# Final output stage: how the residual-add blocks given to GpSimd are divided, and the sync queue's schedule for storing them

A Trainium2 kernel in raw Bass, reviewed for correctness before it was run.

## The reference

~~~python
import jax, jax.numpy as jnp
from jax import lax
import numpy as np
D_MODEL = 2048
BATCH = 1
SEQ = 256
DEPTH = 1
DEC_BATCH = 8
DEC_SEQ = 1
PAST_LEN = 2048
PAGE_SIZE = 128
D_POOL = D_MODEL // 2
POOL_WINDOWS = (2, 4, 8, 16)
POOL_GROUPS = len(POOL_WINDOWS)
POOL_GROUP_DIM = D_POOL // POOL_GROUPS
POOL_BUF = max(POOL_WINDOWS) - 1
N_HEADS = 8
HEAD_DK = D_MODEL // 16
HEAD_DV = D_MODEL // 8
D_QK = N_HEADS * HEAD_DK
D_V = N_HEADS * HEAD_DV
CHUNK = 128
ROPE_BASE = 10000.0
EPS = 1e-6
D_IN = 2 * D_POOL + 2 * D_QK + 2 * D_V
SPLITS = (D_POOL, 2 * D_POOL, 2 * D_POOL + D_QK, 2 * D_POOL + 2 * D_QK, 2 * D_POOL + 2 * D_QK + D_V)
kernel_name = 'pool_retention_gated_hybrid_step'
def rmsnorm(x, g):
    xf = x.astype(jnp.float32)
    xf = xf * lax.rsqrt(jnp.mean(xf * xf, axis=-1, keepdims=True) + EPS)
    return xf * g.astype(jnp.float32)
def rotary(x, start):
    T = x.shape[1]
    half = HEAD_DK // 2
    inv = ROPE_BASE ** (-jnp.arange(half, dtype=jnp.float32) / half)
    pos = start + jnp.arange(T, dtype=jnp.float32)
    ang = pos[:, None] * inv[None, :]
    cos = jnp.cos(ang)[None, :, None, :]
    sin = jnp.sin(ang)[None, :, None, :]
    x1, x2 = x[..., :half], x[..., half:]
    return jnp.concatenate([x1 * cos - x2 * sin, x1 * sin + x2 * cos], axis=-1)
def pool_mixer(xa, buf, start, pool_w, pool_scale):
    B, T, _ = xa.shape
    P = POOL_BUF
    ext = jnp.concatenate([buf.astype(jnp.float32), xa.astype(jnp.float32)], axis=1)
    cs = jnp.concatenate([jnp.zeros((B, 1, D_POOL), jnp.float32), jnp.cumsum(ext, axis=1)], axis=1)
    pos = start + jnp.arange(T)
    outs = []
    for g, w in enumerate(POOL_WINDOWS):
        sl = slice(g * POOL_GROUP_DIM, (g + 1) * POOL_GROUP_DIM)
        win = cs[:, P + 1:P + 1 + T, sl] - cs[:, P + 1 - w:P + 1 - w + T, sl]
        cnt = jnp.minimum(pos + 1, w).astype(jnp.float32)[None, :, None]
        outs.append(win / cnt - ext[:, P:, sl])
    pooled = jnp.stack(outs, axis=2)
    mixed = jnp.einsum('btgc,gcd->btgd', pooled, pool_w).reshape(B, T, D_POOL) * pool_scale
    return mixed, ext[:, -POOL_BUF:]
def retention(q, k, v, S0):
    B, H, T, _ = q.shape
    C = min(CHUNK, T)
    NC = T // C
    lg = jnp.log1p(-jnp.power(2.0, -5.0 - jnp.arange(N_HEADS, dtype=jnp.float32)))
    idx = jnp.arange(C, dtype=jnp.float32)
    diff = idx[:, None] - idx[None, :]
    dmask = jnp.where(diff[None] >= 0, jnp.exp(jnp.maximum(diff, 0.0)[None] * lg[:, None, None]), 0.0)
    q_dec = jnp.exp((idx + 1.0)[None, :] * lg[:, None])[..., None]
    k_dec = jnp.exp((C - 1.0 - idx)[None, :] * lg[:, None])[..., None]
    chunk_dec = jnp.exp(C * lg)[:, None, None]
    def to_chunks(a):
        return jnp.moveaxis(a.reshape(B, H, NC, C, a.shape[-1]), 2, 0)
    def step(S, inp):
        qc, kc, vc = inp
        scores = jnp.einsum('bhld,bhmd->bhlm', qc, kc) * dmask
        o = jnp.einsum('bhlm,bhmv->bhlv', scores, vc) + jnp.einsum('bhld,bhdv->bhlv', qc * q_dec, S)
        S = chunk_dec * S + jnp.einsum('bhld,bhlv->bhdv', kc * k_dec, vc)
        return S, o
    S, o = lax.scan(step, S0, (to_chunks(q), to_chunks(k), to_chunks(v)))
    o = jnp.moveaxis(o, 0, 2).reshape(B, H, T, HEAD_DV)
    return o, S
def mixer_layer(x, c, buf, S0, start, ada_w, ada_b, g_pre, g_post, w_in, pool_w, pool_scale,
                gn_g, w_a_proj, w_b_proj, w_merge, b_merge, w_out):
    B, T, _ = x.shape
    mod = jax.nn.silu(c.astype(jnp.float32)) @ ada_w + ada_b
    shift, scale, gate = jnp.split(mod, 3, axis=-1)
    h = rmsnorm(x, g_pre) * (1.0 + scale[:, None]) + shift[:, None]
    z = h @ w_in
    a_x, a_g, q, k, v, b_g = jnp.split(z, SPLITS, axis=-1)
    y_a, new_buf = pool_mixer(a_x, buf, start, pool_w, pool_scale)
    y_a = y_a * jax.nn.silu(a_g)
    q = rotary(q.reshape(B, T, N_HEADS, HEAD_DK), start)
    k = rotary(k.reshape(B, T, N_HEADS, HEAD_DK), start) * (HEAD_DK ** -0.5)
    v = v.reshape(B, T, N_HEADS, HEAD_DV)
    o, S = retention(q.transpose(0, 2, 1, 3), k.transpose(0, 2, 1, 3), v.transpose(0, 2, 1, 3),
                     S0.astype(jnp.float32))
    o = o.transpose(0, 2, 1, 3)
    mu = jnp.mean(o, axis=-1, keepdims=True)
    var = jnp.mean(jnp.square(o - mu), axis=-1, keepdims=True)
    o = (o - mu) * lax.rsqrt(var + EPS) * gn_g
    y_b = o.reshape(B, T, D_V) * jax.nn.silu(b_g)
    ya = y_a @ w_a_proj
    yb = y_b @ w_b_proj
    gates = jax.nn.sigmoid(h @ w_merge + b_merge)
    g_a, g_b = jnp.split(gates, 2, axis=-1)
    out = rmsnorm((g_a * ya + g_b * yb) @ w_out, g_post)
    y = x.astype(jnp.float32) + gate[:, None] * out
    return y.astype(x.dtype), new_buf.astype(buf.dtype), S.astype(S0.dtype)
def setup_inputs(seed: int = 0) -> dict:
    key = jax.random.key(seed)
    ks = jax.random.split(key, 20)
    f32 = jnp.float32
    nrm = lambda k, shape, s: jax.random.normal(k, shape, f32) * s
    D = D_MODEL
    return {
        'x_prompt': nrm(ks[0], (BATCH, SEQ, D), 1.0),
        'x_sample': nrm(ks[1], (DEC_BATCH, DEC_SEQ, D), 1.0),
        'state_pool': nrm(ks[2], (DEPTH, DEC_BATCH, POOL_BUF, D_POOL), 1.0),
        'state_ret': nrm(ks[3], (DEPTH, DEC_BATCH, N_HEADS, HEAD_DK, HEAD_DV), 0.5),
        'c_prompt': nrm(ks[4], (BATCH, D), 1.0),
        'c_sample': nrm(ks[5], (DEC_BATCH, D), 1.0),
        'ada_w': nrm(ks[6], (DEPTH, D, 3 * D), 0.5 * D ** -0.5),
        'ada_b': nrm(ks[7], (DEPTH, 3 * D), 0.02),
        'g_pre': 1.0 + nrm(ks[8], (DEPTH, D), 0.02),
        'g_post': 1.0 + nrm(ks[9], (DEPTH, D), 0.02),
        'w_in': nrm(ks[10], (DEPTH, D, D_IN), D ** -0.5),
        'pool_w': nrm(ks[11], (DEPTH, POOL_GROUPS, POOL_GROUP_DIM, POOL_GROUP_DIM), POOL_GROUP_DIM ** -0.5),
        'pool_scale': 1.0 + nrm(ks[12], (DEPTH, D_POOL), 0.02),
        'gn_g': 1.0 + nrm(ks[13], (DEPTH, N_HEADS, HEAD_DV), 0.02),
        'w_a_proj': nrm(ks[14], (DEPTH, D_POOL, D), D_POOL ** -0.5),
        'w_b_proj': nrm(ks[15], (DEPTH, D_V, D), D_V ** -0.5),
        'w_merge': nrm(ks[16], (DEPTH, D, 2 * D), D ** -0.5),
        'b_merge': nrm(ks[17], (DEPTH, 2 * D), 0.02),
        'w_out': nrm(ks[18], (DEPTH, D, D), D ** -0.5),
    }
def reference(x_prompt, x_sample, state_pool, state_ret, c_prompt, c_sample, ada_w, ada_b, g_pre, g_post,
              w_in, pool_w, pool_scale, gn_g, w_a_proj, w_b_proj, w_merge, b_merge, w_out):
    xp, xs = x_prompt, x_sample
    pool_p, ret_p, pool_s, ret_s = [], [], [], []
    for l in range(DEPTH):
        params = (ada_w[l], ada_b[l], g_pre[l], g_post[l], w_in[l], pool_w[l], pool_scale[l], gn_g[l],
                  w_a_proj[l], w_b_proj[l], w_merge[l], b_merge[l], w_out[l])
        buf0 = jnp.zeros((xp.shape[0], POOL_BUF, D_POOL), state_pool.dtype)
        S00 = jnp.zeros((xp.shape[0], N_HEADS, HEAD_DK, HEAD_DV), state_ret.dtype)
        xp, bp, sp = mixer_layer(xp, c_prompt, buf0, S00, 0, *params)
        xs, bs, ss = mixer_layer(xs, c_sample, state_pool[l], state_ret[l], PAST_LEN, *params)
        pool_p.append(bp)
        ret_p.append(sp)
        pool_s.append(bs)
        ret_s.append(ss)
    new_pool_prompt = jnp.stack(pool_p, axis=0)
    new_ret_prompt = jnp.stack(ret_p, axis=0)
    new_pool_sample = jnp.stack(pool_s, axis=0)
    new_ret_sample = jnp.stack(ret_s, axis=0)
    return (xp, xs, new_pool_prompt, new_ret_prompt, new_pool_sample, new_ret_sample)
_drawn_inputs = setup_inputs
def setup_inputs(seed=0):
    import zlib
    import numpy as np
    out = dict(_drawn_inputs(seed))
    spreads = {}
    factors = {'g_post': 8.0, 'pool_scale': 8.0, 'gn_g': 8.0, 'b_merge': 8.0}
    for name, (base, spread) in spreads.items():
        noise = np.random.default_rng([zlib.crc32(name.encode()), seed]).standard_normal(out[name].shape)
        drawn = base * np.exp(spread * noise) if base else spread * noise
        out[name] = __import__('jax').numpy.asarray(drawn.astype(out[name].dtype))
    for name, factor in factors.items():
        out[name] = (out[name] * factor).astype(out[name].dtype)
    return out
~~~

## The kernel before

This version passed the check below.

Parts that the change does not touch are left out, as marked.

~~~python
import numpy as np
import concourse.bass as bass
from concourse import mybir
from contextlib import ExitStack
D_MODEL = 2048
TP = 256
TS = 8
NT = TP + TS
KT = D_MODEL // 128
NC = 1 + TS
D_POOL = D_MODEL // 2
WINDOWS = (2, 4, 8, 16)
POOL_BUF = max(WINDOWS) - 1
H = 8
DK = D_MODEL // 16
DV = D_MODEL // 8
PAST_LEN = 2048
EPS = 1e-6
UNIT = KT * 128
AW = 256
V_GPRE, V_GPOST, V_ADAB, V_BMERGE, V_PSCALE = 0, 16, 32, 80, 112
V_N = 120
HC_KD0, HC_KD1, HC_GAMMA, HC_GN = TP, TP + 1, TP + 2, TP + 3
HC_N = TP + 5
Y_DVE, Y_POOL = ((0, 2), (2, 5), (5, 8), (8, 10), (10, 11)), ((11, 14), (14, 16))
U3_FIRST = 4
def outs(a, c, after_ya=False):
    i = 6 * a + c
    if not isinstance(a, int):
        return i + (9 if after_ya else 1)
    return i + 1 if i < 64 else (64 + 2 * (i - 63) if i < 72 else i + 9)
def build(nc, stream, ada0, ada1, xT, cT, vec, headc, trig, ident_in, sel_in, cnt_in, poolw, spool,
          sret, yT, npool_p, npool_s, nret_p, nret_s, v_dram):
    f32, f32r = mybir.dt.float32, mybir.dt.float32r
    ALU, ACT, AX = mybir.AluOpType, mybir.ActivationFunctionType, mybir.AxisListType
    ctx = ExitStack()
    with ctx:
        def sb(name, shape, dt=f32, stack=ctx):
            return stack.enter_context(nc.sbuf_tensor(name, shape, dt))
        def sem(name):
            return ctx.enter_context(nc.semaphore(name))
        with ExitStack() as start:
            unit3_lo = sb("unit3_lo", [128, UNIT], f32r, start)
        raw = sb("raw", [128, 3, UNIT])
        w_hi = sb("w_hi", [128, 3, UNIT], f32r)
        w_lo = sb("w_lo", [128, 2, UNIT], f32r)
        h_hi = sb("h_hi", [128, KT, NT], f32r)
        h_lo = sb("h_lo", [128, KT, NT], f32r)
        cpad = sb("cpad", [128, KT, 32])
        c_in = sb("c_in", [128, KT, NC])
        part = sb("part", [128, 2, AW])
        vecs = sb("vecs", [128, V_N])
        ident = sb("ident", [128, 128])
        ones = sb("ones", [128, 128])
        sel = sb("sel", [128, NC])
        eps_t = sb("eps_t", [128, 1])
        eps_sqrt = sb("eps_sqrt", [128, 1])
        mod_scale = sb("mod_scale", [128, 2, NC])
        mod_shift = sb("mod_shift", [128, 2, NC])
        gate_g = sb("gate_g", [128, KT, NC])
        with ExitStack() as start:
            unit4 = sb("unit4", [128, 2, UNIT], f32r, start)
        early = ExitStack()
        ada_ring = sb("ada_ring", [128, 4, UNIT], f32, early)
        x_t = sb("x_t", [128, KT, NT], f32, early)
        early.close()
        yb_hi = sb("yb_hi", [128, KT, NT], f32r)
        yb_lo = sb("yb_lo", [128, KT, NT], f32r)
        mid = ExitStack()
        ya_hi = sb("ya_hi", [128, KT // 2, NT], f32r, mid)
        ya_lo = sb("ya_lo", [128, KT // 2, NT], f32r, mid)
        work = sb("work", [128, 4, 16 + TP], f32, mid)
        qk_t = sb("qk_t", [128, 2, NT], f32, mid)
        v_t = sb("v_t", [128, 2, NT], f32, mid)
        scm = sb("scm", [128, 512], f32, mid)
        v_nat = sb("v_nat", [128, 512], f32, mid)
        v_cen = sb("v_cen", [128, 2, DV], f32, mid)
        v_sum = sb("v_sum", [128, 2], f32, mid)
        v_mean = sb("v_mean", [128, 2], f32, mid)
        os_sum = sb("os_sum", [128, 2], f32, mid)
        os_mean = sb("os_mean", [128, 2], f32, mid)
        kd = sb("kd", [128, 2, 128], f32, mid)
        with ExitStack() as start:
            unit2_lo = sb("unit2_lo", [128, UNIT], f32r, start)
        v_all = sb("v_all", [128, DV // 2, 2, TS], f32, mid)
        with ExitStack() as start:
            unit3_hi = sb("unit3_hi", [128, UNIT], f32r, start)
        s_t = sb("s_t", [128, TS, DV], f32, mid)
        sp_t = sb("sp_t", [128, DV], f32, mid)
        o_t = sb("o_t", [128, 2, NT], f32, mid)
        sq_t = sb("sq_t", [128, 2, NT], f32, mid)
        osum = sb("osum", [128, NT], f32, mid)
        osum_hi = sb("osum_hi", [128, NT], f32r, mid)
        osum_lo = sb("osum_lo", [128, NT], f32r, mid)
        ones_r = sb("ones_r", [128, 128], f32r, mid)
        rstd = sb("rstd", [128, NT], f32, mid)
        bg_t = sb("bg_t", [128, 2, NT], f32, mid)
        qpad = sb("qpad", [128, TS, 32], f32, mid)
        trig_t = sb("trig_t", [128, 2, NT], f32, mid)
        hc = sb("hc", [128, HC_N], f32, mid)
        gn_cur = sb("gn_cur", [128, 2], f32, mid)
        ext = sb("ext", [128, 2, 16 + TP], f32, mid)
        exts = sb("exts", [128, 2, TS, 16], f32, mid)
        sp_in = sb("sp_in", [128, 2, TS, POOL_BUF], f32, mid)
        nps_t = sb("nps_t", [128, 2, TS, POOL_BUF], f32, mid)
        npp_t = sb("npp_t", [128, 8, POOL_BUF], f32, mid)
        cnt_t = sb("cnt_t", [128, 4, 16], f32, mid)
        win_s = sb("win_s", [128, 2, TS], f32, mid)
        mid.close()
        late = ExitStack()
        m_hi = sb("m_hi", [128, KT, NT], f32r, late)
        ya_out = sb("ya_out", [128, KT, NT], f32, late)
        m_lo = sb("m_lo", [128, KT, NT], f32r, late)
        gate_ring = sb("gate_ring", [128, 2, UNIT], f32, late)
        sig_a = sb("sig_a", [128, NT], f32, late)
        sig_b = sb("sig_b", [128, NT], f32, late)
        yb_out = sb("yb_out", [128, NT], f32, late)
        m_f = sb("m_f", [128, NT], f32, late)
        late.close()
        h_f = v_t
        q_raw, q_swap, q_cos = work[:, 0, 0:NT], work[:, 1, 0:NT], work[:, 2, 0:NT]
        pooled, pool_w, sil_a, ya_f = v_t, v_nat, qk_t, trig_t
        banks = [ctx.enter_context(nc.psum_tensor(f"bank{n}", [128, 512], f32)) for n in range(8)]
        P = banks[0:2]
        TR, TV, SC, O0, O1, ST = banks[2:8]
        const_in = sem("const_in")
        x_in = sem("x_in")
        trig_in = sem("trig_in")
        raw_loaded = [sem(f"raw_loaded{s}") for s in range(3)]
        hi_ready, lo_ready = sem("hi_ready"), sem("lo_ready")
        proj_done, taken = sem("proj_done"), sem("taken")
        ada_loaded = [sem(f"ada_loaded{s}") for s in range(4)]
        ada_used, part_ready, sel_done = sem("ada_used"), sem("part_ready"), sem("sel_done")
        mod_ready, hf_ready, h_hi_ready, h_lo_ready = sem("mod_ready"), sem("hf_ready"), sem("h_hi_ready"), sem("h_lo_ready")
        c_zero, c_ready, const_ready = sem("c_zero"), sem("c_ready"), sem("const_ready")
        x_sq, x_sum, x_ms, x_std, x_rstd, xn_ready = (sem("x_sq"), sem("x_sum"), sem("x_ms"), sem("x_std"),
                                                      sem("x_rstd"), sem("xn_ready"))
        hs_mul = sem("hs_mul")
        head_in, state_in, state_out, sp_out = sem("head_in"), sem("state_in"), sem("state_out"), sem("sp_out")
        rot_mul, rotated, qpad_ready = sem("rot_mul"), sem("rotated"), sem("qpad_ready")
        v_stored, v_spread = sem("v_stored"), sem("v_spread")
        step_a, step_b, step_c, step_d, step_e = (sem(f"step_{x}") for x in ("a", "b", "c", "d", "e"))
        vnat_ready, kd_ready, scm_ready = sem("vnat_ready"), sem("kd_ready"), sem("scm_ready")
        o_ready, sp_ready, s_scaled, s_new, os_ready = sem("o_ready"), sem("sp_ready"), sem("s_scaled"), sem("s_new"), sem("os_ready")
        vmean_ready, vcen_ready, osmean_ready, oscen_ready = (sem("vmean_ready"), sem("vcen_ready"), sem("osmean_ready"),
                                                              sem("oscen_ready"))
        o_samples, sq_ready, sqs_ready, sqhi_ready, sqlo_ready = (
            sem("o_samples"), sem("sq_ready"), sem("sqs_ready"), sem("sqhi_ready"), sem("sqlo_ready"))
        std_ready, rstd_ready, ynorm_ready, yf_ready, yhi_ready, ylo_ready, gn_saved = (
            sem("std_ready"), sem("rstd_ready"), sem("ynorm_ready"), sem("yf_ready"), sem("yhi_ready"), sem("ylo_ready"), sem("gn_saved"))
        spool_in, poolw_in, spool_out = sem("spool_in"), sem("poolw_in"), sem("spool_out")
        exts_old, win_ready, win_step, wins_ready = sem("exts_old"), sem("win_ready"), sem("win_step"), sem("wins_ready")
        head_cols, pooled_ready, pool_mm = sem("head_cols"), sem("pooled_ready"), sem("pool_mm")
        yaf_ready, yahi_ready, yalo_ready, npool_ready, ppool_ready, ppool_out = (
            sem("yaf_ready"), sem("yahi_ready"), sem("yalo_ready"), sem("npool_ready"), sem("ppool_ready"), sem("ppool_out"))
        gate_loaded = [sem(f"gate_loaded{s}") for s in range(2)]
        gate_used, gpart_ready, gsel_done, gbias_ready, gate_ready = (
            sem("gate_used"), sem("gpart_ready"), sem("gsel_done"), sem("gbias_ready"), sem("gate_ready"))
        merge_mul, mf_ready, mhi_ready, mlo_ready = (
            sem("merge_mul"), sem("mf_ready"), sem("mhi_ready"), sem("mlo_ready"))
        out_sq, out_acc, out_gated, last_sq, out_ms, out_std, out_rstd = (
            sem("out_sq"), sem("out_acc"), sem("out_gated"), sem("last_sq"), sem("out_ms"), sem("out_std"), sem("out_rstd"))
        x_again, y_scaled, y_ready, y_out = sem("x_again"), sem("y_scaled"), sem("y_ready"), sem("y_out")
        y_scaled_p, y_ready_p = sem("y_scaled_p"), sem("y_ready_p")
        EARLY_HI = [w_hi[:, 0, :], w_hi[:, 1, :], w_hi[:, 2, :], unit3_hi[:, :], unit4[:, 0, :]]
        EARLY_LO = [w_lo[:, 0, :], w_lo[:, 1, :], unit2_lo[:, :], unit3_lo[:, :],
                    unit4[:, 1, :]]
        EARLY_BANK = [P[0], P[1], O1, ST, P[0]]
        x_late = raw[:, :, :].rearrange("p s n -> p (s n)")[:, 0:KT * NT].rearrange("p (k t) -> p k t", k=KT)
        block = ctx.enter_context(nc.Block())
        @block.sync
        def _(sp):
            def load(a, c):
                i = 6 * a + c
                if not isinstance(a, int) or i >= 3:
                    sp.wait_ge(lo_ready, i - 2)
                if isinstance(a, int) and i == 6:
                    sp.wait_ge(proj_done, 4)
                sp.dma_start(raw[:, c % 3, :], stream[i]).then_inc(raw_loaded[c % 3], 16)
            sp.dma_start(c_in[:, :, :], cT).then_inc(const_in, 16)
            sp.dma_start(vecs[:, :], vec).then_inc(const_in, 16)
            sp.dma_start(ident[:, :], ident_in).then_inc(const_in, 16)
            sp.dma_start(sel[:, :], sel_in).then_inc(const_in, 16)
            sp.dma_start(x_t[:, :, :], xT).then_inc(x_in, 16)
            for s in range(4):
                sp.dma_start(ada_ring[:, s, :], ada0[s]).then_inc(ada_loaded[s], 16)
            load(0, 0)
            load(0, 1)
            def ada_load(p):
                for s in range(4):
                    sp.wait_ge(ada_used, 4 * p + s - 3)
                    sp.dma_start(ada_ring[:, s, :], ada0[4 * p + s]).then_inc(ada_loaded[s], 16)
            with sp.Fori(1, 6) as p:
                ada_load(p)
            load(0, 2)
            ada_load(6)
            load(0, 3)
            ada_load(7)
            load(0, 4)
            sp.dma_start(trig_t[:, :, :], trig).then_inc(trig_in, 16)
            load(0, 5)
            sp.dma_start(hc[:, :], headc[0]).then_inc(head_in, 16)
            sp.dma_start(cnt_t[:, :, :], cnt_in).then_inc(trig_in, 16)
            load(0, 6)
            load(0, 7)
            sp.dma_start(s_t[:, :, :], sret[0]).then_inc(state_in, 16)
            def head_stores(g):
                sp.wait_ge(sp_ready, g + 1)
                sp.dma_start(nret_p[g], sp_t[:, :]).then_inc(sp_out, 16)
                sp.wait_ge(s_new, 2 * g + 2)
                sp.dma_start(nret_s[g], s_t[:, :, :]).then_inc(state_out, 16)
            def v_to_dram(h):
                sp.wait_ge(taken, 6 * h + 4)
                sp.dma_start(v_dram, v_t[:, :, TP:NT]).then_inc(v_stored, 16)
            def spread_v(h):
                sp.wait_ge(v_stored, 16 * h + 16)
                sp.dma_start(v_all[:, :, :, :], v_dram.unsqueeze(0).to_broadcast([128, 128, 2, TS])).then_inc(v_spread, 16)
            v_to_dram(0)
            load(0, 8)
            spread_v(0)
            with sp.Fori(1, H) as h:
                for c in range(6):
                    if c == 2:
                        sp.wait_ge(gn_saved, h)
                        sp.wait_ge(s_scaled, h)
                        sp.dma_start(hc[:, :], headc[h]).then_inc(head_in, 16)
                    if c == 4:
                        head_stores(h - 1)
                    if c == 5:
                        sp.wait_ge(state_out, 16 * h)
                        sp.wait_ge(step_c, h)
                        sp.dma_start(s_t[:, :, :], sret[h]).then_inc(state_in, 16)
                        v_to_dram(h)
                    load(h, c + 3)
                    if c == 5:
                        spread_v(h)
            for i in range(51, 75):
                g, r = divmod(i - 51, 4)
                if g < 4 and r == 2:
                    if g >= 1:
                        sp.wait_ge(exts_old, g)
                    sp.dma_start(sp_in[:, :, :, :], spool[g]).then_inc(spool_in, 16)
                    if g == 0:
                        sp.wait_ge(step_b, H)
                    else:
                        sp.wait_ge(pool_mm, g)
                    sp.dma_start(pool_w[:, :], poolw[g]).then_inc(poolw_in, 16)
                if i == 52:
                    head_stores(H - 1)
                if r == 1 and 1 <= g <= 4:
                    sp.wait_ge(npool_ready, g)
                    sp.dma_start(npool_s[g - 1], nps_t[:, :, :, :]).then_inc(spool_out, 16)
                if i == 68:
                    sp.wait_ge(ppool_ready, 4)
                    sp.dma_start(npool_p, npp_t[:, :, :]).then_inc(ppool_out, 16)
                load(8, i - 48)
            sp.wait_ge(ylo_ready, H)
            sp.wait_ge(yalo_ready, 4)
            sp.wait_ge(state_out, 16 * H)
            sp.wait_ge(sp_out, 16 * H)
            sp.wait_ge(spool_out, 64)
            sp.wait_ge(ppool_out, 16)
            for s in range(2):
                sp.dma_start(gate_ring[:, s, :], ada1[s]).then_inc(gate_loaded[s], 16)
            with sp.Fori(0, 7) as it:
                for c in range(6):
                    load(12 + it, c + 3)
                    if c in (4, 5):
                        s = c - 4
                        sp.wait_ge(gate_used, 2 * it + s + 1)
                        sp.dma_start(gate_ring[:, s, :], ada1[2 * it + 2 + s]).then_inc(gate_loaded[s], 16)
            for c in range(6):
                load(19, c + 3)
            for i in range(123, 136):
                load(20, i - 120)
            sp.wait_ge(lo_ready, 136)
            sp.dma_start(x_late, xT).then_inc(x_again, 16)
            for q in range(len(Y_DVE)):
                if q in (2, 4):
                    sp.wait_ge(y_ready_p, q // 2)
                    k0, k1 = Y_POOL[q // 2 - 1]
                    sp.dma_start(yT[:, k0:k1, :], ya_out[:, k0:k1, :]).then_inc(y_out, 16)
                sp.wait_ge(y_ready, q + 1)
                k0, k1 = Y_DVE[q]
                sp.dma_start(yT[:, k0:k1, :], ya_out[:, k0:k1, :]).then_inc(y_out, 16)
            sp.wait_ge(y_out, 16 * (len(Y_DVE) + len(Y_POOL)))
        @block.tensor
        def _(pe):
            def ada_unit(bank, w, half):
                for k in range(8):
                    j = k % 4
                    mm = pe.matmul(bank[32 * j:32 * j + 32, 0:AW], cpad[:, 8 * half + k, :],
                                   w[:, AW * k:AW * k + AW], start=(half == 0 and k < 4),
                                   stop=(half == 1 and k >= 4), tile_position=(0, 32 * j))
                return mm
            def select(bank, kind):
                for t in range(2):
                    col = (2 * kind + t) * 16
                    mm = pe.matmul(bank[:, col:col + NC], part[:, kind, 128 * t:128 * t + 128], sel[:, :],
                                   start=True, stop=True)
                return mm
            def sum_up(out, wh, wl, hi, lo, ks, depth=KT):
                for k in ks:
                    cols = slice(128 * k, 128 * k + 128)
                    pe.matmul(out, wh[:, cols], hi[:, k, :], start=(k == 0), stop=False)
                    pe.matmul(out, wh[:, cols], lo[:, k, :], start=False, stop=False)
                    mm = pe.matmul(out, wl[:, cols], hi[:, k, :], start=False, stop=(k == depth - 1))
                return mm
            def products(c, par, hi, lo, ks, depth=KT, m=0):
                at = m * depth * 128
                return sum_up(P[par][:, 0:NT], w_hi[:, c % 3, at:UNIT], w_lo[:, c % 2, at:UNIT], hi, lo, ks, depth)
            def early_products(i, ks):
                return sum_up(EARLY_BANK[i][:, 0:NT], EARLY_HI[i], EARLY_LO[i], h_hi, h_lo, ks)
            def project(a, c, hi, lo, depth=KT, parts=1, after_ya=False, last=None):
                i = 6 * a + c
                pe.wait_ge(lo_ready, i + 1)
                first = outs(a, c, after_ya) - parts
                for m in range(parts):
                    par = (c + m) % 2 if parts == 1 else m % 2
                    if isinstance(a, int) and i == 5:
                        pe.wait_ge(taken, 2)
                    elif not isinstance(a, int) or first + m >= 2:
                        pe.wait_ge(taken, first + m - 1)
                    if last:
                        products(c, par, hi, lo, range(last[0]), depth, m)
                    else:
                        products(c, par, hi, lo, range(depth), depth, m).then_inc(proj_done, 1)
                if last:
                    pe.wait_ge(last[1], last[2])
                    for m in range(parts):
                        par = (c + m) % 2 if parts == 1 else m % 2
                        products(c, par, hi, lo, range(last[0], depth), depth, m).then_inc(proj_done, 1)
            pe.wait_ge(const_in, 64)
            pe.wait_ge(c_ready, 1)
            pe.wait_ge(const_ready, 1)
            def ada_pair(p, between=None):
                for s in range(4):
                    kind, half = divmod(s, 2)
                    if between:
                        between(s)
                    pe.wait_ge(ada_loaded[s], 16 * p + 16)
                    if half == 0 and p > 0:
                        pe.wait_ge(part_ready, 2 * p - 1 + kind)
                    ada_unit((TR, TV)[kind], ada_ring[:, s, :], half).then_inc(ada_used, 1)
                if p > 0:
                    pe.wait_ge(mod_ready, 2 * p)
                for kind in range(2):
                    pe.wait_ge(part_ready, 2 * p + 1 + kind)
                    select(SC, kind).then_inc(sel_done, 1)
            pe.wait_ge(x_sum, KT // 2)
            pe.matmul(O0[:, 0:NT], ones[:, :], osum[:, :], start=True, stop=True).then_inc(x_ms, 1)
            ada_pair(0)
            pe.wait_ge(lo_ready, 2)
            used = 0
            for p in range(1, 6):
                ada_pair(p)
                ready = (0, 0, 0, 4, 8, 10)[p]
                if ready:
                    pe.wait_ge(h_lo_ready, ready // 2)
                    for i in range(2):
                        early_products(i, range(used, ready))
                used = ready
            def unit2_between(s):
                if s == 2:
                    pe.wait_ge(lo_ready, 3)
                    pe.wait_ge(h_lo_ready, 6)
                    early_products(2, range(6))
                if s == 3:
                    early_products(2, range(6, 12))
            def unit3_between(s):
                if s == 2:
                    pe.wait_ge(lo_ready, 4)
                    early_products(3, range(U3_FIRST))
            ada_pair(6, unit2_between)
            for i in range(2):
                early_products(i, range(used, 12))
            pe.wait_ge(h_lo_ready, 7)
            for i in range(3):
                early_products(i, range(12, KT - 2))
            ada_pair(7, unit3_between)
            early_products(3, range(U3_FIRST, KT - 2))
            pe.wait_ge(h_lo_ready, 8)
            for i in range(4):
                early_products(i, range(KT - 2, KT)).then_inc(proj_done, 1)
            pe.wait_ge(lo_ready, 5)
            pe.wait_ge(taken, 1)
            early_products(4, range(KT)).then_inc(proj_done, 1)
            def a_step(h):
                pe.wait_ge(rotated, 2 * h + 2)
                pe.wait_ge(taken, 6 * h + 4)
                if not (isinstance(h, int) and h == 0):
                    pe.wait_ge(os_ready, 2 * h)
                q, k = qk_t[:, 0, :], qk_t[:, 1, :]
                for c in range(2):
                    pe.transpose(TR[:, 128 * c:128 * c + 128], k[:, 128 * c:128 * c + 128], ident[:, :])
                for c in range(2):
                    for t in range(2):
                        pe.transpose(TV[:, 256 * c + 128 * t:256 * c + 128 * t + 128],
                                     v_t[:, t, 128 * c:128 * c + 128], ident[:, :])
                pe.matmul(SC[:, 0:256], k[:, 0:128], q[:, 0:256], start=True, stop=True)
                pe.matmul(SC[:, 256:384], k[:, 128:256], q[:, 128:256], start=True, stop=True).then_inc(step_a, 1)
            def b_step(h):
                pe.wait_ge(vcen_ready, 2 * h + 2)
                pe.wait_ge(scm_ready, 2 * h + 2)
                if not (isinstance(h, int) and h == 0):
                    pe.wait_ge(std_ready, h)
                    pe.wait_ge(o_ready, 2 * h)
                for t, bank in enumerate((O0, O1)):
                    pe.matmul(bank[:, 0:256], v_cen[:, 0, 128 * t:128 * t + 128], scm[:, 0:256], start=True, stop=False)
                    mm = pe.matmul(bank[:, 128:256], v_cen[:, 1, 128 * t:128 * t + 128], scm[:, 256:384],
                                   start=False, stop=True)
                pe.wait_ge(kd_ready, 2 * h + 2)
                pe.wait_ge(vnat_ready, 2 * h + 2)
                if not (isinstance(h, int) and h == 0):
                    pe.wait_ge(o_samples, h)
                pe.matmul(ST[:, 0:256], kd[:, 0, :], v_nat[:, 0:256], start=True, stop=False)
                pe.matmul(ST[:, 0:256], kd[:, 1, :], v_nat[:, 256:512], start=False, stop=True).then_inc(step_b, 1)
            def c_step(g):
                pe.wait_ge(s_new, 2 * g + 2)
                pe.wait_ge(qpad_ready, g + 1)
                for b in range(TS):
                    j, i = b % 4, b // 4
                    mm = pe.matmul(SC[32 * j:32 * j + 32, 256 * i:256 * i + 256], qpad[:, b, :], s_t[:, b, :],
                                   start=True, stop=True, tile_position=(0, 32 * j))
                mm.then_inc(step_c, 1)
            def d_step(g):
                pe.wait_ge(oscen_ready, 2 * g + 2)
                pe.wait_ge(sp_ready, g + 1)
                for n in range(4):
                    mm = pe.matmul(ST[:, 4 * n:4 * n + 4], scm[:, 128 * n:128 * n + 128], ident[:, 0:128:32],
                                   start=True, stop=True)
                mm.then_inc(step_d, 1)
            def e_step(g):
                pe.wait_ge(sqlo_ready, g + 1)
                pe.matmul(O0[:, 0:NT], ones_r[:, :], osum_hi[:, :], start=True, stop=False)
                pe.matmul(O0[:, 0:NT], ones_r[:, :], osum_lo[:, :], start=False, stop=True).then_inc(step_e, 1)
            def head(h, first=False):
                for c in range(6):
                    if not (first and c < 5):
                        project(h, c, h_hi, h_lo)
                    if not first and 1 <= c < 4:
                        (c_step, d_step, e_step)[c - 1](h - 1)
                    if c == 4:
                        a_step(h)
                    if c == 5:
                        b_step(h)
            pe.wait_ge(const_ready, 3)
            head(0, first=True)
            with pe.Fori(1, H) as h:
                head(h)
            for g in range(4):
                for r in range(4):
                    project(8, 4 * g + r, h_hi, h_lo)
                    if g == 0 and r > 0:
                        (c_step, d_step, e_step)[r - 1](H - 1)
                pe.wait_ge(pooled_ready, 3 * g + 3)
# ... lines 457 to 465 left out
            for u in range(8):
                project(8, 16 + u, ya_hi, ya_lo, depth=8, parts=2, last=(6, yalo_ready, 4) if u == 0 else None)
            pe.wait_ge(ylo_ready, H)
            pe.wait_ge(yaf_ready, 8)
            def merge(it, first=False):
                a = 12 + it
                for c in range(6):
                    if c % 3 < 2:
                        project(a, c, h_hi, h_lo, after_ya=True)
                    else:
                        project(a, c, yb_hi, yb_lo, after_ya=True)
                    if c in (1, 3):
# ... lines 478 to 491 left out
            for c in range(6):
                project(20, c, m_hi, m_lo, last=(KT - 1, mlo_ready, KT) if c == 0 else None)
            for c in range(6):
                project(21, c, m_hi, m_lo)
# ... lines 496 to 502 left out
        def _(act):
            def split(a, c, after_ya=False):
# ... lines 505 to 511 left out
                elif not isinstance(a, int):
                    act.wait_ge(proj_done, outs(a, c - 3, after_ya))
                else:
                    act.wait_ge(proj_done, outs(0, i - 3))
                act.activation(hi, raw[:, c % 3, :], ACT.Copy).then_inc(hi_ready, 1)
# ... lines 517 to 594 left out
            def head(h, first=False):
                evac_qk(h, 0)
                split(h, 5 if first else 3)
                evac_qk(h, 1)
                if first:
                    evac_v(h, 0, EARLY_BANK[2])
                    evac_v(h, 1, EARLY_BANK[3])
                else:
                    evac_os(h - 1)
                    split(h, 4)
# ... lines 605 to 618 left out
                if first:
                    split(h, 7)
                else:
                    y_hi(h - 1)
                evac_bg(h, 0)
# ... lines 624 to 632 left out
            for g in range(4):
                for t in range(2):
                    act.wait_ge(proj_done, 49 + 4 * g + t)
                    if g >= 1:
                        act.wait_ge(npool_ready, g)
                        act.wait_ge(pooled_ready, 3 * g)
                    else:
                        act.wait_ge(const_ready, 2)
                    act.activation(ext[:, t, 16:16 + TP], P[t][:, 0:TP], ACT.Copy)
# ... lines 642 to 652 left out
                for t in range(2):
# ... lines 654 to 656 left out
                    if g == 0:
                        act.wait_ge(s_new, 2 * H)
                        act.wait_ge(qpad_ready, H)
                    else:
                        act.wait_ge(yaf_ready, 2 * g)
                    act.activation(sil_a[:, t, :], P[t][:, 0:NT], ACT.Silu).then_inc(taken, 1)
# ... lines 663 to 680 left out
            def merge(it, first=False):
                a = 12 + it
                for c in range(6):
# ... lines 684 to 690 left out
                    elif j == 1:
                        act.activation(sig_b[:, :], bank, ACT.Sigmoid, bias=vecs[:, bass.ds(V_BMERGE + 16 + n, 1)]).then_inc(taken, 1)
                    else:
                        act.activation(yb_out[:, :], bank, ACT.Copy).then_inc(taken, 1)
                    if j == 0 and not (first and c == 0):
# ... lines 696 to 722 left out
        def _(pool):
# ... lines 724 to 759 left out
            pool.wait_ge(x_again, 16)
            for q, (k0, k1) in enumerate(Y_POOL):
                y = ya_out[:, k0:k1, :]
                pool.tensor_tensor(y, y, yb_out[:, :].unsqueeze(1).to_broadcast([128, k1 - k0, NT]), ALU.mult).then_inc(y_scaled_p, 1)
                pool.wait_ge(y_scaled_p, q + 1)
                pool.tensor_tensor(y, y, x_late[:, k0:k1, :], ALU.add).then_inc(y_ready_p, 1)
        @block.vector
        def _(dve):
            def split(a, c, after_ya=False):
# ... lines 769 to 775 left out
                elif not isinstance(a, int):
                    dve.wait_ge(proj_done, outs(a, c - 2, after_ya))
                else:
                    dve.wait_ge(proj_done, outs(0, i - 2))
                dve.tensor_tensor(lo, raw[:, c % 3, :], hi.bitcast(f32), ALU.subtract).then_inc(lo_ready, 1)
# ... lines 781 to 785 left out
            for n in range(KT // 2):
                dve.wait_ge(x_sq, n + 1)
                pair = (sq_t, bg_t)[n % 2]
                if n == 0:
                    dve.tensor_tensor(osum[:, :], pair[:, 0, :], pair[:, 1, :], ALU.add).then_inc(x_sum, 1)
                else:
                    dve.tensor_tensor(pair[:, 0, :], pair[:, 0, :], pair[:, 1, :], ALU.add).then_inc(hs_mul, 1)
                    dve.wait_ge(hs_mul, n)
# ... lines 794 to 802 left out
            HM = KT // 2 - 1
            def make_h(p):
# ... lines 805 to 808 left out
                for kind, mod in enumerate((mod_scale, mod_shift)):
                    at = V_ADAB + (16 if kind == 0 else 0)
                    bias = vecs[:, bass.ds(2 * p + at, 2)].unsqueeze(2).to_broadcast([128, 2, NC])
                    got = SC[:, 32 * kind:32 * kind + 32].rearrange("p (t n) -> p t n", t=2)[:, :, 0:NC]
# ... lines 813 to 839 left out
            def rotate(h, c):
                n = 2 * h + c
                dve.wait_ge(taken, 6 * h + c + 1)
                scale = 1.0 if c == 0 else DK ** -0.5
                if not (isinstance(h, int) and h == 0):
                    dve.wait_ge(step_a, h)
# ... lines 846 to 914 left out
            def head(h, first=False):
                rotate(h, 0)
                if not first:
                    update_state(h - 1, 1)
                split(h, 5 if first else 2)
                rotate(h, 1)
                pad_q(h)
# ... lines 922 to 945 left out
            for g in range(4):
# ... lines 947 to 957 left out
                if g == 0:
                    collect(H - 1)
                else:
                    split_ya(g - 1)
                if g == 1:
# ... lines 963 to 965 left out
                if g == 0:
                    dve.wait_ge(step_a, H)
                else:
                    dve.wait_ge(pool_mm, g)
                    dve.wait_ge(spool_out, 16 * g)
# ... lines 971 to 1057 left out
            dve.wait_ge(x_again, 16)
            for q, (k0, k1) in enumerate(Y_DVE):
                y = ya_out[:, k0:k1, :]
                dve.tensor_tensor(y, y, yb_out[:, :].unsqueeze(1).to_broadcast([128, k1 - k0, NT]), ALU.mult).then_inc(y_scaled, 1)
                dve.wait_ge(y_scaled, q + 1)
                dve.tensor_tensor(y, y, x_late[:, k0:k1, :], ALU.add).then_inc(y_ready, 1)
def constants():
    f = np.float32
# ... lines 1066 to 1086 left out
def kernel(x_prompt, x_sample, state_pool, state_ret, c_prompt, c_sample, ada_w, ada_b, g_pre, g_post,
# ... lines 1088 to 1090 left out
    A = lambda x: np.asarray(x)
# ... lines 1092 to 1133 left out
    for name, a in ins.items():
        arrays[name] = np.ascontiguousarray(a)
        aps[name] = nc.dram_tensor(name, a.shape, mybir.dt.from_np(a.dtype), kind="ExternalInput").ap()
    for name, shape in outputs.items():
        aps[name] = nc.dram_tensor(name, shape, mybir.dt.float32, kind="ExternalOutput").ap()
    aps["v_dram"] = nc.dram_tensor("v_dram", (128, 2, TS), mybir.dt.float32, kind="Internal").ap()
# ... lines 1140 to 1148 left out
~~~

## The change

The last stage scales `ya_out` by the row statistic, adds the residual `x_late` and stores the result to `yT`, with the 16 feature tiles shared between the Vector engine and GpSimd. The change cuts GpSimd's share from two blocks into three smaller ones, so that its first results are ready sooner and the last piece is short. The sync queue's interleaving of GpSimd stores between Vector stores is rewritten to choose its slots by the length of `Y_DVE`.

~~~diff
--- before.py
+++ after.py
@@ -21,9 +21,9 @@
 V_GPRE, V_GPOST, V_ADAB, V_BMERGE, V_PSCALE = 0, 16, 32, 80, 112
 V_N = 120
 HC_KD0, HC_KD1, HC_GAMMA, HC_GN = TP, TP + 1, TP + 2, TP + 3
 HC_N = TP + 5
-Y_DVE, Y_POOL = ((0, 2), (2, 5), (5, 8), (8, 10), (10, 11)), ((11, 14), (14, 16))
+Y_DVE, Y_POOL = ((0, 2), (2, 5), (5, 8), (8, 10), (10, 11)), ((11, 13), (13, 15), (15, 16))
 U3_FIRST = 4
 def outs(a, c, after_ya=False):
     i = 6 * a + c
     if not isinstance(a, int):
@@ -275,11 +275,11 @@
                 load(20, i - 120)
             sp.wait_ge(lo_ready, 136)
             sp.dma_start(x_late, xT).then_inc(x_again, 16)
             for q in range(len(Y_DVE)):
-                if q in (2, 4):
-                    sp.wait_ge(y_ready_p, q // 2)
-                    k0, k1 = Y_POOL[q // 2 - 1]
+                if q in (1, 3) and len(Y_DVE) == 4 or q in (2, 4) and len(Y_DVE) == 5:
+                    sp.wait_ge(y_ready_p, (q + 1) // 2)
+                    k0, k1 = Y_POOL[(q + 1) // 2 - 1] if len(Y_DVE) == 4 else Y_POOL[q // 2 - 1]
                     sp.dma_start(yT[:, k0:k1, :], ya_out[:, k0:k1, :]).then_inc(y_out, 16)
                 sp.wait_ge(y_ready, q + 1)
                 k0, k1 = Y_DVE[q]
                 sp.dma_start(yT[:, k0:k1, :], ya_out[:, k0:k1, :]).then_inc(y_out, 16)
~~~

## The check

The check is the build for the chip, then a run in the instruction-level simulator with its race detector on. The run must end, and the outputs must be finite and agree with the reference within bounds. The ways it can end:

A. it passes
B. a data race: two accesses to the same memory (SBUF, PSUM or DRAM) that nothing orders, a PSUM bank conflict among them
C. a semaphore race: a wait that different increments can meet, or an increment or clear that is not ordered with a wait and can change what the wait sees
D. deadlock or hang: instructions wait on each other for ever, whether the build finds the cycle, the simulator stops, or the run times out
E. NaN or inf turns up in an output or on the way
F. wrong values: finite, but they differ from the reference by more than the check allows
G. a read of memory that was never written or still holds another tile's data, or an access out of bounds
H. the build refuses the kernel: no space, an operand or instruction that the hardware rules do not allow, or a check of the builder such as low-precision accumulation
I. the chip stops the program with an error

## The review, before the run

The change touches only the tail: the tables `Y_DVE` and `Y_POOL`, and the sync loop that stores `yT`. The GpSimd and Vector loops iterate over the tables and pick up new lengths on their own.

**Coverage of tiles.** `Y_DVE` is still (0,2), (2,5), (5,8), (8,10), (10,11). `Y_POOL` is now (11,13), (13,15), (15,16). Together they cover 0 to 16 with no overlap, so the two engines write disjoint parts of `ya_out`.

**GpSimd loop.** It makes three trips. Each trip multiplies, increments `y_scaled_p`, waits for `q + 1`, adds, and increments `y_ready_p`. The wait between the two instructions orders the in-place read after write. `y_ready_p` ends at 3. The one-tile block (15,16) gives a `[128, 1, NT]` broadcast, the same form that the Vector loop already uses for (10,11).

**Inputs of the tail.** `x_late` reuses `raw`. It is loaded after `sp.wait_ge(lo_ready, 136)`, and both compute engines wait for `x_again` at 16. `yb_out` and `ya_out` have the same producers and guards as before, and the smaller blocks do not change when the first trip may begin.

**Sync loop, trip by trip.** `len(Y_DVE)` is 5, so the condition `q in (1, 3) and len(Y_DVE) == 4 or q in (2, 4) and len(Y_DVE) == 5` reduces to q equal to 2 or 4.
- q = 0 and q = 1 store Vector blocks (0,2) and (2,5).
- q = 2 waits for `y_ready_p` at (2 + 1) // 2 = 1 and takes `Y_POOL[q // 2 - 1]`, which is `Y_POOL[0]`, tiles 11 to 13. It then stores Vector block (5,8).
- q = 3 stores Vector block (8,10).
- q = 4 waits for `y_ready_p` at 5 // 2 = 2 and takes `Y_POOL[1]`, tiles 13 to 15. It then stores Vector block (10,11).

Each wait covers exactly the block stored after it, so these stores do not race with GpSimd. The conditional expression on the right of `k0, k1 =` also parses as intended.

The loop has only two slots for GpSimd stores, while the table now holds three blocks. `Y_POOL[2]`, tile 15, is computed but no `dma_start` sends it to `yT`.

**Count on `y_out`.** This is the place that deserves the least trust. The DMAs issued are five Vector stores and two GpSimd stores, seven in all. Each adds 16, so `y_out` can reach 112. The closing line is `sp.wait_ge(y_out, 16 * (len(Y_DVE) + len(Y_POOL)))`, which now asks for 16 * (5 + 3) = 128. Before the change it asked for 16 * 7 = 112, which matched.

None of the code shown increments `y_out` anywhere else. The sync engine therefore waits at 112 for 128 for ever. The other engines have finished by then, so no instruction remains that could release it.

**Which failure shows first.** The missing tile of `yT` would give an unwritten output, but the run has to end before the outputs are compared, and it does not end. No new race precedes it: GpSimd's third block has no reader, and `y_out` is waited on only once, for its total. The build has nothing new to refuse, since the buffers, dtypes and instruction forms are unchanged. Numerics are unaffected, because splitting a block does not alter any element's arithmetic.

Chances: A 1%, B 1%, C 1%, D 94%, E 0.5%, F 0.5%, G 1%, H 0.5%, I 0.5%.

Forecast: D

## The result

The version deadlocked.

~~~text
DeadlockException: Deadlock detected!
simulate(): machine quiescent with 5 timeline(s) still parked — deadlock:
  core 0 I-6007: parked on SemWait { wait: SyncWait { sync_type: semaphore, id: 206, ant_name: Some("y_out"), wait_mode: sem_ge_imm, wait_value: Some(128), wait_reg: None }, receive_overhead_ns: 0 }
  core 0 I-6013: parked on SemWait { wait: SyncWait { sync_type: semaphore, id: 97, ant_name: Some("barrier_Pool_Activation_PE_DVE_SP_release"), wait_mode: sem_ge_imm, wait_value: Some(1), wait_reg: None }, receive_overhead_ns: 4 }
  core 0 I-6015: parked on SemWait { wait: SyncWait { sync_type: semaphore, id: 97, ant_name: Some("barrier_Pool_Activation_PE_DVE_SP_release"), wait_mode: sem_ge_imm, wait_value: Some(1), wait_reg: None }, receive_overhead_ns: 12 }
  core 0 I-6017: parked on SemWait { wait: SyncWait { sync_type: semaphore, id: 97, ant_name: Some("barrier_Pool_Activation_PE_DVE_SP_release"), wait_mode: sem_ge_imm, wait_value: Some(1), wait_reg: None }, receive_overhead_ns: 11 }
  core 0 I-6021: parked on SemWait { wait: SyncWait { sync_type: semaphore, id: 96, ant_name: Some("barrier_Pool_Activation_PE_DVE_SP_gather"), wait_mode: sem_ge_imm, wait_value: Some(4), wait_reg: None }, receive_overhead_ns: 8 }
  The program has branches, so an instruction said to be still to come may never run.
  Core 0: SP is stuck at I-6007 (UnconditionalBranch, just after kernel.py:285): y_out (Sem206) is 112 and must be >= 128. Everything found on this core that adds to it has run; SP I-468 (DMACopy, kernel.py:285) is the last in program order.
  Core 0: PE is stuck at I-6015 (EventSemaphore, just after kernel.py:501): barrier_Pool_Activation_PE_DVE_SP_release (Sem97) is 0 and must be >= 1. PL I-6022 (EventSemaphore) would add 4, but comes 1 instruction after I-6021, where PL is stuck.
  Core 0: ACT is stuck at I-6013 (EventSemaphore, just after kernel.py:721): barrier_Pool_Activation_PE_DVE_SP_release (Sem97) is 0 and must be >= 1. PL I-6022 (EventSemaphore) would add 4, but comes 1 instruction after I-6021, where PL is stuck.
  Core 0: PL is stuck at I-6021 (EventSemaphore, just after kernel.py:765): barrier_Pool_Activation_PE_DVE_SP_gather (Sem96) is 3 and must be >= 4. SP I-6018 (Drain, just after kernel.py:285) would add 1, but comes 1 instruction after I-6007, where SP is stuck.
  Core 0: DVE is stuck at I-6017 (EventSemaphore, just after kernel.py:1063): barrier_Pool_Activation_PE_DVE_SP_release (Sem97) is 0 and must be >= 1. PL I-6022 (EventSemaphore) would add 4, but comes 1 instruction after I-6021, where PL is stuck.
~~~

## The repair

A later version passed the same check. Against the failing version:

~~~diff
--- before.py
+++ after.py
@@ -16,19 +16,19 @@
 DV = D_MODEL // 8
 PAST_LEN = 2048
 EPS = 1e-6
 UNIT = KT * 128
 AW = 256
 V_GPRE, V_GPOST, V_ADAB, V_BMERGE, V_PSCALE = 0, 16, 32, 80, 112
 V_N = 120
 HC_KD0, HC_KD1, HC_GAMMA, HC_GN = TP, TP + 1, TP + 2, TP + 3
 HC_N = TP + 5
-Y_DVE, Y_POOL = ((0, 2), (2, 5), (5, 8), (8, 10), (10, 11)), ((11, 13), (13, 15), (15, 16))
+Y_DVE, Y_POOL = ((0, 2), (2, 5), (5, 8), (8, 10), (10, 11)), ((11, 15), (15, 16))
 U3_FIRST = 4
 def outs(a, c, after_ya=False):
     i = 6 * a + c
     if not isinstance(a, int):
         return i + (9 if after_ya else 1)
     return i + 1 if i < 64 else (64 + 2 * (i - 63) if i < 72 else i + 9)
 def build(nc, stream, ada0, ada1, xT, cT, vec, headc, trig, ident_in, sel_in, cnt_in, poolw, spool,
           sret, yT, npool_p, npool_s, nret_p, nret_s, v_dram):
     f32, f32r = mybir.dt.float32, mybir.dt.float32r
~~~

## Why

**The fault.** Two lines that depend on each other were left out of step. The changed table gives GpSimd three blocks:

`Y_POOL = ((11, 13), (13, 15), (15, 16))`

The sync loop has only two places that store a GpSimd block. With `len(Y_DVE)` at 5, its new condition reduces to `q in (2, 4)`, the same two slots as before.

The closing wait is not tied to those slots. It counts table entries:

`sp.wait_ge(y_out, 16 * (len(Y_DVE) + len(Y_POOL)))`

**The arithmetic.** Each store adds 16 to `y_out`. The totals after each trip are:
- q = 0: one Vector store, 16.
- q = 1: one Vector store, 32.
- q = 2: `Y_POOL[0]` and a Vector store, 64.
- q = 3: one Vector store, 80.
- q = 4: `Y_POOL[1]` and a Vector store, 112.

The wait asks for 16 * (5 + 3) = 128. `Y_POOL[2]`, tile 15, is computed by GpSimd but never sent to `yT`, so the last 16 never arrive.

**Code order.** The waiter is the last wait in the sync engine's own code, after the whole store loop. There is no holder later in any stream, because the missing `dma_start` does not exist. The tool says so: `y_out (Sem206) is 112 and must be >= 128. Everything found on this core that adds to it has run`. It gives the stuck instruction as an `UnconditionalBranch`; the value 128 identifies it as this wait.

The other four parked engines are a consequence. They have passed their own code and stand in the barrier that ends the block. GpSimd gathers arrivals there and has 3 of 4. The fourth is a sync-engine `Drain`, which comes one instruction after the stuck wait. PE, ACT and DVE wait for a release that GpSimd posts only after its gather completes. So all four wait on the sync engine, and the sync engine waits on a store that is absent. There is no cycle.

**The repair.** It changes one line, and only the second half of it matters:

`Y_POOL = ((11, 15), (15, 16))`

With two blocks the two slots store both of them. Slot q = 2 sends tiles 11 to 14 after `y_ready_p` reaches 1. Slot q = 4 sends tile 15 after it reaches 2. The wait asks for 16 * 7 = 112, which the seven stores provide. Tiles 0 to 15 are all stored, so this is a cure and does not merely silence the check.

The split point at 15 has no part in the cure. By the counts any two-block split of 11 to 16 would do; the split at 14 passed with the earlier loop and is not run with the rewritten one.

The rewritten sync condition stays as it was. For five Vector blocks it yields the same waits (1 and 2) and indices (0 and 1) as the old code. Its four-block branch also has only two slots and is never taken here.

Lowering the wait to 112 while keeping three blocks would let the sync engine go on but leave tile 15 of `yT` unwritten (not run). Keeping three blocks with the wait at 128 needs a third GpSimd store, of tile 15, after a wait for `y_ready_p` at 3 (not run).

**Not settled.** No timing is shown, so nothing tells whether three GpSimd blocks would have been faster.

## On a chip

The fault would hang a chip as well: no instruction can raise `y_out` from 112 to 128, and the Trainium skill's page "Debugging Trainium Hangs" lists unsatisfiable semaphore waits as a cause of kernel hangs, with an execute timeout as the outcome. Tile 15 of `yT` would also be left unstored, which rests on the code. No chip run is shown.

## The review in hindsight

The review was right, in cause and in letter. The deciding step was to unroll the sync loop with `len(Y_DVE)` at 5 and list which `Y_POOL` index each slot stores, which left `Y_POOL[2]` without a `dma_start`. It then set the increments actually issued, 112, against the wait's 128, the same two numbers that the tool reports.

It also ordered the two symptoms correctly. The unstored tile would damage the output, but the run has to end before outputs are compared.

One phrase is loose: "The other engines have finished by then". They had finished their own code but were parked in the barrier that closes the block, waiting for the sync engine to arrive. This changes nothing in the conclusion, since none of them could raise `y_out`.

## What to carry to other kernels

When a work table changes length, list every loop that consumes it and check that each entry is both produced and stored, by index. A wait whose value comes from `len()` of a table must be compared with the increments the code really issues, especially where some stores sit in slots chosen by conditions instead of a loop over that table. When many engines are parked, look first for the one whose semaphore has no increment left to come; the engines parked in a closing barrier may only be waiting for it. A wait that asks for too much may be the sign of missing work, so lowering it can hide an unwritten output.
